# A change to a kernel

A Trainium2 kernel in raw Bass. Each change is traced through the code before it is run; then its result is given, and at the end why.

## The inputs

From the reference program:

~~~python
D_MODEL = 1024
BATCH = 1
SEQ = 1024
DEPTH = 1
HEAD_DIM = 64
N_HEADS = D_MODEL // HEAD_DIM
N_SB_HEADS = N_HEADS // 2
N_DSA_HEADS = N_HEADS - N_SB_HEADS
SB_WIDTH = N_SB_HEADS * HEAD_DIM
DSA_WIDTH = N_DSA_HEADS * HEAD_DIM
MIX_WIDTH = SB_WIDTH + DSA_WIDTH
KV_LORA = D_MODEL // 4
N_IDX_HEADS = 4
IDX_DIM = 64
TOPK_MAX = 256
Q_BLOCK = 128
D_FF = -(-8 * D_MODEL // (3 * 256)) * 256
RMS_EPS = 1e-6
IN_SIZES = (SB_WIDTH, SB_WIDTH, SB_WIDTH,
            DSA_WIDTH, KV_LORA,
            N_IDX_HEADS * IDX_DIM, IDX_DIM,
            N_IDX_HEADS)
IN_COLS = sum(IN_SIZES)
kernel_name = "hybrid_stickbreak_dsa_adaln_block"
_drawn_inputs = setup_inputs
def setup_inputs(seed: int = 0) -> dict:
    key = jax.random.key(seed)
    ks = jax.random.split(key, 20)
    nrm = lambda k, shape, s: jax.random.normal(k, shape, jnp.float32) * s
    gain = lambda k, shape: 1.0 + nrm(k, shape, 0.02)
    L, D = DEPTH, D_MODEL
    return {
        "x": nrm(ks[0], (BATCH, SEQ, D), 1.0),
        "c": nrm(ks[1], (BATCH, D), 1.0),
        "w_mod": nrm(ks[2], (L, D, 6 * D), 0.5 * D ** -0.5),
        "b_mod": nrm(ks[3], (L, 6 * D), 0.02),
        "norm1_gain": gain(ks[4], (L, D)),
        "norm2_gain": gain(ks[5], (L, D)),
        "w_in": nrm(ks[6], (L, D, IN_COLS), D ** -0.5),
        "kv_gain": gain(ks[7], (L, KV_LORA)),
        "w_uk": nrm(ks[8], (L, KV_LORA, HEAD_DIM), KV_LORA ** -0.5),
        "w_uv": nrm(ks[9], (L, KV_LORA, HEAD_DIM), KV_LORA ** -0.5),
        "sb_out_gain": gain(ks[10], (L, SB_WIDTH)),
        "dsa_out_gain": gain(ks[11], (L, DSA_WIDTH)),
        "w_o": nrm(ks[12], (L, MIX_WIDTH, D), MIX_WIDTH ** -0.5),
        "w_gate": nrm(ks[13], (L, D, D_FF), D ** -0.5),
        "w_up": nrm(ks[14], (L, D, D_FF), D ** -0.5),
        "w_down": nrm(ks[15], (L, D_FF, D), D_FF ** -0.5),
        "w_mod_final": nrm(ks[16], (D, 2 * D), 0.5 * D ** -0.5),
        "b_mod_final": nrm(ks[17], (2 * D,), 0.02),
        "final_gain": gain(ks[18], (D,)),
    }
def setup_inputs(seed=0):
    import zlib
    import numpy as np
    out = dict(_drawn_inputs(seed))
    spreads = {}
    factors = {'norm2_gain': 8.0,
     'kv_gain': 8.0,
     'sb_out_gain': 23.408,
     'dsa_out_gain': 24.233,
     'final_gain': 8.796,
     'b_mod_final': 2.94}
    for name, (base, spread) in spreads.items():
        noise = np.random.default_rng([zlib.crc32(name.encode()), seed]).standard_normal(out[name].shape)
        drawn = base * np.exp(spread * noise) if base else spread * noise
        out[name] = __import__('jax').numpy.asarray(drawn.astype(out[name].dtype))
    for name, factor in factors.items():
        out[name] = (out[name] * factor).astype(out[name].dtype)
    return out
~~~

## The kernel

This version passes the check below. Parts that the changes do not touch are left out, as marked.

~~~python
from contextlib import ExitStack
import concourse.bass as bass
from concourse import mybir
F32 = mybir.dt.float32
F32R = mybir.dt.float32r
I32 = mybir.dt.int32
ALU = mybir.AluOpType
ACT = mybir.ActivationFunctionType
AX = mybir.AxisListType
P = 128
SEQ = 1024
D = 1024
NT = SEQ // P
KD = D // P
HD = 64
NH = 8
NPAIR = NH // 2
# ... lines 18 to 24 left out
HALF = SEQ // 2
# ... lines 26 to 32 left out
R_BMOD, R_N1, R_N2, R_KV, R_SBG, R_DG, R_C, R_BF, R_FG = 0, 48, 56, 64, 66, 70, 74, 82, 98
# ... lines 34 to 40 left out
    def sem(self, name):
        self.used.append(self.nc.alloc_semaphore(name=name))
        return self.used[-1]
# ... lines 44 to 49 left out
def sbuf(nc, ctx, name, shape, dt=F32):
    return ctx.enter_context(nc.sbuf_tensor(name, shape, dt))
def psum(nc, ctx, name, shape, dt=F32):
    return ctx.enter_context(nc.psum_tensor(name, shape, dt))
# ... lines 54 to 56 left out
def tile_products(pe, ps, wh, wl, xh, xl, halves=2):
# ... lines 58 to 64 left out
def phase0(nc, k, g, A, base, then):
    at = lambda name, shape, kb, dt=F32, more=0: nc.alloc_sbuf_tensor_at(name, shape, dt, offset=base + 1024 * kb + more)
# ... lines 67 to 154 left out
    def scalar(act):
# ... lines 156 to 165 left out
        def factors(b):
# ... lines 167 to 169 left out
            for t in range(4 * b, 4 * b + 4):
                act.activation(g.b1[:, t:t + 1], ps_m[:, t:t + 1], ACT.Identity, bias=g.cols[:, t:t + 1]).then_inc(ab, 1)
                act.activation(g.a1[:, t:t + 1], ps_m[:, KD + t:KD + t + 1], ACT.Identity, bias=ab1[:, t:t + 1],
                               scale=g.cols[:, R_N1 + t:R_N1 + t + 1]).then_inc(ab, 1)
# ... lines 174 to 288 left out
def phase1(nc, k, g, A, scr, before, load_first_head):
    with ExitStack() as ctx:
# ... lines 291 to 293 left out
        wh = sbuf(nc, ctx, "win_hi", [P, 2, KD, P], F32R)
# ... lines 295 to 379 left out
        def weights_high(act, i, n):
            w = width(n)
            act.wait_ge(raw_loaded[n % 2], i * 8 + 16 * (n // 2 + 1))
            if n == T_IKW:
                act.activation(w2h[:, :, 0:w], raw[:, n % 2, :, 0:w], ACT.Copy).then_inc(whi, 1)
# ... lines 385 to 387 left out
            act.activation(wh[:, n % 2, :, 0:w], raw[:, n % 2, :, 0:w], ACT.Copy).then_inc(whi, 1)
# ... lines 389 to 432 left out
        def sync(sp):
            def store(i, n):
                for x, (part, ready) in enumerate(((evh, hi), (evl, lo))):
                    sp.wait_ge(ready, i + (n + 1))
                    sp.dma_start(scr[bass.ds(i + (n - N1), 1), x].rearrange("a p n -> (a p) n"),
                                 part[:, n % 2].bitcast(F32)).then_inc(spill[n % 2], 16)
# ... lines 439 to 454 left out
            sp.dma_start(wkr[:, :, 0:HD], A["w_uk"][0].rearrange("(t p) n -> p t n", p=P)).then_inc(kvw, 16)
            sp.dma_start(wkr[:, :, HD:P], A["w_uv"][0].rearrange("(t p) n -> p t n", p=P)).then_inc(kvw, 16)
# ... lines 457 to 474 left out
        def scalar(act):
            def evac(i, n, scale):
# ... lines 477 to 480 left out
                act.activation(evf[0:m, n % 2], ps_p[0:m, n % 2], ACT.Copy, scale=scale).then_inc(full, 1)
            def e_hi(i, n, dst=None, again=False):
# ... lines 483 to 486 left out
                act.activation(evh[0:m, n % 2] if dst is None else dst, evf[0:m, n % 2], ACT.Copy).then_inc(hi, 1)
# ... lines 488 to 505 left out
            act.activation(g.wtok[:], ps_s[:, 0, 0:NIH * NT].rearrange("p (a b) -> p a b", b=NIH),
                           ACT.Copy, scale=0.5).then_inc(wtk, 1)
# ... lines 508 to 532 left out
            for t in range(2):
                act.activation(wks[:, t], wkr[:, t], ACT.Copy, scale=g.cols[:, R_KV + t:R_KV + t + 1]).then_inc(kvs, 1)
            act.wait_ge(kvs, 2)
            act.activation(wkh[:], wks[:], ACT.Copy).then_inc(kvh, 1)
# ... lines 537 to 547 left out
            act.activation(ssv[:], ps_s[:, 0, 0:NT], ACT.Copy, scale=1.0 / KV).then_inc(ssn, 1)
# ... lines 549 to 552 left out
            for i in range(NT):
                act.activation(rl[:, 0, P * i:P * i + P], ps_s[:, 1, P * i:P * i + P], ACT.Copy,
                               scale=g.rkv[:, i:i + 1]).then_inc(kvt, 1)
            act.wait_ge(kvt, NT)
            act.activation(g.vd[:, :, 0:HD], rl[:, 0].rearrange("p (b d) -> p b d", b=NT)[:, :, HD:P],
                           ACT.Copy).then_inc(vdc, 1)
# ... lines 559 to 561 left out
            act.activation(rl[0:HD, 1], ps_s[0:HD, 0], ACT.Copy).then_inc(kfl, 1)
            for top in (0, HD):
                act.activation(g.kdh[top:top + HD], ps_s[0:HD, 0], ACT.Copy).then_inc(kdh, 1)
# ... lines 565 to 578 left out
        def gpsimd(pool):
# ... lines 580 to 609 left out
            pool.tensor_tensor(wkl[:], wks[:], wkh[:].bitcast(F32), ALU.subtract).then_inc(kvl, 1)
# ... lines 611 to 615 left out
            pool.tensor_scalar(ssv[:], ssv[:], 1.0, EPS, ALU.mult, ALU.add).then_inc(ssn, 1)
# ... lines 617 to 619 left out
            pool.tensor_copy(g.vd[:, :, HD:P], rl[:, 0].rearrange("p (b d) -> p b d", b=NT)[:, :, HD:P]).then_inc(vdc, 1)
# ... lines 621 to 624 left out
            pool.tensor_tensor(g.kdl[0:HD], rl[0:HD, 1], g.kdh[0:HD].bitcast(F32), ALU.subtract).then_inc(kdl, 1)
# ... lines 626 to 692 left out
        def vector(dve):
# ... lines 694 to 707 left out
            for u, (i, h) in enumerate(units):
# ... lines 709 to 711 left out
                if h == 0:
                    dve.tensor_scalar(s, rl[:, u % 2, 0:w], g.wtok[:, i, 0:1], None, ALU.mult).then_inc(scd, 1)
                else:
                    dve.wait_ge(scd, u)
                    dve.scalar_tensor_tensor(out=s, in0=rl[:, u % 2, 0:w], scalar=g.wtok[:, i, h:h + 1], in1=s,
                                             op0=ALU.mult, op1=ALU.add).then_inc(scd, 1)
# ... lines 718 to 732 left out
            dve.tensor_scalar(key[:, b], cnt[:, b], float(TOPK), -2.0 ** 31, ALU.is_lt, ALU.mult).then_inc(tk, 1)
# ... lines 734 to 817 left out
def attention_plan(heads, lead, extra, slots):
# ... lines 819 to 829 left out
    done_by = [max(n for n, u in enumerate(units) if u[0] == gr) + 1 for gr in range(nr // 4)]
    late = range(slots)
    bank, follows, row_follows, last, used = {}, {}, {}, {}, {}
    for r in range(steps):
# ... lines 834 to 842 left out
        for x, e in enumerate(events):
            among = [soon] if x == 0 and soon in free and len(kept) < len(events) else kept
            bank[e] = min(among, key=lambda b: used.get(b, -1))
            follows[e] = last.get(bank[e])
            last[bank[e]], used[bank[e]] = e, len(bank)
    return rows, units, of_step, end, done_by, bank, follows, row_follows
def attention(nc, k, g, A, scr, p1, base):
    NZ, LEAD, VSTEP = 3, 5, 3
    SBR, SBG, SBP = NH * NT, 2 * NH, NPAIR
    lag = lambda gr: 5 if upper(gr) else 3 if gr < SBG else 2
    def values_at(r):
        return r < SBR and r % (2 * NT) == VSTEP
    def extra(r, end):
        v = [("v", 2 * (r // (2 * NT)) + x) for x in range(2)] if values_at(r) else []
        return v, [("s", gr) for gr in range(SBG, 2 * SBG) if end.get(gr, -99) == r]
    rows, units, of_step, end, done_by, bank, follows, row_follows = attention_plan(2 * NH, LEAD, extra, NZ)
    NR, STEPS = len(rows), len(of_step)
    NB, NPB, NA = 3, 2, 4
    KB = 1024
    at = lambda name, shape, kb, dt=F32, more=0: nc.alloc_sbuf_tensor_at(name, shape, dt, offset=base + KB * kb + more)
# ... lines 863 to 875 left out
    nm, sm, rs = (at(name, [P, SBR], 44, more=256 * x) for x, name in enumerate(("neg_max", "prob_sum", "prob_rsum")))
    qs = [at("d_q_stack0", [P, SEQ], 64, F32R), at("d_q_stack1", [P, SEQ], 45, F32R)]
    wm = at("wmod_c", [P, 2, HALF], 32)
    prod = at("mod_prod_c", [P, HALF], 36)
    spr = at("rsum_spread", [P, 2, HALF], 51)
    with ExitStack() as ctx:
# ... lines 882 to 887 stand in the diff
    wo_loaded = k.sem("wo_loaded")
    v_tr = k.sem("sb_v_transposed")
    v_rdy = k.sem("sb_v_ready")
    z_rdy = k.sem("z_ready")
# ... lines 892 to 897 left out
    tt = k.sem("neg_logits_ready")
# ... lines 899 to 902 left out
    vd = k.sem("o_added")
# ... lines 904 to 907 left out
    olr = k.sem("oT_lo_ready")
    wml = k.sems("wmc_loaded", 2)
    mpr = k.sem("modc_product")
    mad = k.sem("modc_added")
    rc = k.sem("d_rsum_ready")
    sd = k.sem("rsum_spread_done")
# ... lines 914 to 920 stand in the diff
    def by_act(n):
        gr, b = units[n]
        return b % 2 == (0 if upper(gr) or gr < SBG else 1)
    def copied(n):
# ... lines 925 to 930 left out
    def spread(r):
        return [gr for gr in end if gr >= SBG and end[gr] == r]
    def paired(r, steps):
        return [gr for gr in end if gr % 4 >= 2 and end[gr] + lag(gr) + steps == r]
    def squared(r, steps):
        return [gr for gr in range(2 * SBG) if gr in paired(r - (0 if upper(gr) else 2), steps)]
    NMOD, NMODS = KD * (8 - MODB), 10
    def mods_until(r):
        if r <= SBR:
            return NMODS * r // SBR
        return NMODS + (NMOD - NMODS) * min(r - SBR, SBR - 4) // (SBR - 4)
# ... lines 942 to 945 left out
    def squares_added(n):
        return (2 * SBP - 2) * (n // (2 * SBP)) + max(0, n % (2 * SBP) - 2)
    def out_parts(gr):
        stage, pair, G = gr // SBG, gr // 4 % SBP, upper(gr)
        x = slice(HALF * G, HALF * G + HALF)
        hi, lo = ((g.osb_hi, g.osb_lo), (g.od_hi, g.od_lo))[stage]
# ... lines 952 to 964 left out
    def sync(sp):
        def load_mod(n):
# ... lines 967 to 970 left out
            sp.dma_start(wm[:, n % 2], A["w_mod"][0][P * t:P * t + P, col:col + HALF]).then_inc(wml[n % 2], 16)
# ... lines 972 to 986 left out
        for h in range(NH):
# ... lines 988 to 990 left out
            elif h == 1:
                sp.wait_ge(mul, SBR)
# ... lines 993 to 999 left out
            if h == 0:
                sp.wait_ge(z_rdy, SBR)
                sp.wait_ge(v_tr, NH)
            if h < 4:
                sp.dma_start(g.wo_raw[:, h], A["w_o"][0][P * h:P * h + P, :]).then_inc(wo_loaded, 16)
        for n in range(mods_by(2 * NH - 1), NMOD):
            load_mod(n)
        sp.wait_ge(wo_loaded, 16 * 4)
    def scalar(act):
        act.preload_act_table_set("sigmoid_and_others")
        def betas(r):
# ... lines 1011 to 1016 left out
            act.activation(z[:, r % NZ, 0:w], z[:, r % NZ, 0:w], ACT.Sigmoid, scale=-1.0).then_inc(omr, 1)
        betas(0)
        for r in range(STEPS):
            if r + 1 < SBR:
                betas(r + 1)
            if r == SBR:
                act.preload_act_table_set("exp_and_others")
            if SBR < r <= NR:
                y = r - 1
                w, gr = P * (rows[y][1] + 1), y // 4
                p, c = a[gr % 2][:, rows[y][1] % 4, 0:w], 4 * (gr - SBG) + rows[y][1] % 4
                act.wait_ge(tt, y - SBR + 1)
                act.activation(p, p, ACT.Exp, scale=-1.0, bias=nm[:, y - SBR:y - SBR + 1],
                               accum_out=sm[:, c:c + 1]).then_inc(ex, 1)
            if values_at(r):
                y = r // (2 * NT)
                for x in range(2):
                    act.wait_ge(v_tr, 2 * y + x + 1)
                    if y >= 2:
                        act.wait_ge(vd, done_by[4 * y - 5])
# ... lines 1037 to 1042 stand in the diff
                s = slice(left(n), HALF)
                act.wait_ge(td, n + 1)
                if n >= NA:
                    act.wait_ge(vd, n - NA + 1)
                act.activation(aT[:, n % NA, s], place(("u", n))[:, s], ACT.Copy).then_inc(cpa, 1)
            for gr in spread(r):
                d = gr - SBG
                lanes = slice(HD * (gr // 2 % 2), HD * (gr // 2 % 2) + HD)
# ... lines 1051 to 1053 left out
                act.activation(spr[lanes, upper(gr)], place(("s", gr))[lanes], ACT.Copy).then_inc(sc, 1)
            for gr in paired(r, 1):
# ... lines 1056 to 1058 left out
                act.activation(hi[:, pair, x], of[:, G], ACT.Copy).then_inc(ohr, 1)
            for gr in squared(r, 1):
# ... lines 1061 to 1064 left out
                elif squares_added(n):
                    act.wait_ge(sqa, squares_added(n))
                act.activation(sq[:] if pair else g.sqsum[:, stage, x], of[:, G], ACT.Square).then_inc(sqr, 1)
    def gpsimd(pool):
# ... lines 1069 to 1073 left out
        def modulate(n):
# ... lines 1075 to 1080 left out
            pool.tensor_tensor(prod[:] if t else g.macc[c], wm[:, n % 2],
                               g.csil[:, t:t + 1].to_broadcast([P, HALF]), ALU.mult).then_inc(mpr, 1)
# ... lines 1083 to 1086 left out
        for r in range(STEPS):
            gr = r // 4
            if r < SBR:
                w = P * (rows[r][1] + 1)
                pool.wait_ge(scd, r + 1)
                if gr >= 2:
                    pool.wait_ge(td, done_by[gr - 2])
                pool.tensor_tensor(a[gr % 2][:, rows[r][1] % 4, 0:w], bt[:, r % NB, 0:w],
                                   pb[:, r % NPB, SEQ - w + 1:SEQ + 1], ALU.mult).then_inc(mul, 1)
            for n in mods_at(r):
                added += modulate(n)
            for gr in paired(r, 2):
# ... lines 1099 to 1103 left out
                pool.tensor_tensor(lo[:, pair, x], of[:, G], hi[:, pair, x].bitcast(F32), ALU.subtract).then_inc(olr, 1)
# ... lines 1105 to 1110 left out
    def vector(dve):
        dve.wait_ge(cset, 1 + NPB)
        for r in range(STEPS):
            y, gr = r - SBR, r // 4
            if r < SBR:
# ... lines 1116 to 1119 left out
                dve.tensor_tensor_scan(pb[:, r % NPB, SEQ - w:SEQ][:, ::-1], z[:, r % NZ, 0:w][:, ::-1],
                                       zero[:].to_broadcast([P, w]), 1.0, ALU.mult, ALU.add).then_inc(scd, 1)
# ... lines 1122 to 1126 left out
            elif r < NR:
                h, i = rows[y]
                w = P * (i + 1)
                if y == 0:
                    dve.wait_ge(mul, SBR)
                    dve.wait_ge(p1.sl, p1.SL_ALL)
                dve.wait_ge(zr, y + 1)
                dve.wait_ge(td, done_by[gr - 2])
# ... lines 1135 to 1140 stand in the diff
                s = slice(left(n), HALF)
                dve.wait_ge(td, n + 1)
                if n >= NA:
                    dve.wait_ge(vd, n - NA + 1)
                dve.tensor_copy(aT[:, n % NA, s], place(("u", n))[:, s]).then_inc(cpd, 1)
            if y >= 5 and r % 4 == 1 and y // 4 <= SBG:
                d = y // 4 - 1
                dve.wait_ge(ex, 4 * d + 4)
                dve.reciprocal(rs[:, 4 * d:4 * d + 4], sm[:, 4 * d:4 * d + 4]).then_inc(rc, 1)
            for gr in ended(r, 1):
                lanes, G = slice(HD * (gr // 2 % 2), HD * (gr // 2 % 2) + HD), upper(gr)
                dve.wait_ge(vd, done_by[gr])
                if gr >= 4:
                    dve.wait_ge(olr, out_index(gr) - 1)
                    dve.wait_ge(sqr, out_index(gr) - 1)
                if gr < SBG:
                    dve.tensor_copy(of[lanes, G], o[lanes]).then_inc(od, 1)
                else:
                    dve.wait_ge(sc, gr - SBG + 1)
                    dve.tensor_tensor(of[lanes, G], o[lanes], spr[lanes, G], ALU.mult).then_inc(od, 1)
            for gr in paired(r, 2):
                if gr in LASTG:
                    stage, pair, G, x, hi, lo = out_parts(gr)
                    dve.wait_ge(ohr, out_index(gr) + 1)
                    dve.tensor_tensor(lo[:, pair, x], of[:, G], hi[:, pair, x].bitcast(F32), ALU.subtract).then_inc(oll, 1)
            for gr in squared(r, 2):
                if gr in LASTG:
                    stage, pair, G, x, hi, lo = out_parts(gr)
                    dve.wait_ge(sqr, out_index(gr) + 1)
                    if gr == LASTG[0]:
                        dve.wait_ge(sqa, squares_added(2 * 2 * SBP - 1) - 1)
                    dve.tensor_tensor(g.sqsum[:, stage, x], g.sqsum[:, stage, x], sq[:], ALU.add).then_inc(sql, 1)
    def tensor(pe):
        def await_freed(e):
            if e is None:
# ... lines 1176 to 1179 left out
            elif kind == "s":
                pe.wait_ge(sc, n - SBG + 1)
            else:
                pe.wait_ge(*copied(n))
        def logits(r):
# ... lines 1185 to 1195 left out
            if r >= NZ:
                if r - NZ < SBR:
                    pe.wait_ge(scd, r - NZ + 1)
                else:
                    pe.wait_ge(tt, y - NZ + 1)
            await_freed(row_follows.get(r))
            block = slice(P * i, P * i + P)
            for c in range(0, w, HALF):
                x = slice(c, min(c + HALF, w))
# ... lines 1205 to 1218 left out
        def await_place(r, e):
            await_freed(follows[e])
            if r + NZ - 1 < NR and bank[e] == ("z", (r + NZ - 1) % NZ) and r >= 1:
                if r - 1 < SBR:
# ... lines 1223 to 1228 stand in the diff
                pe.wait_ge(v_loaded, 32 * (y + 1))
                for x in range(2):
                    await_place(r, ("v", 2 * y + x))
                    for b in range(4):
                        for part in vt:
                            last = pe.matmul(place(("v", 2 * y + x))[:, P * b:P * b + P],
                                             part[:, P * (4 * x + b):P * (4 * x + b) + P], g.identr[:],
                                             start=(part is vt[0]), stop=(part is vt[1]))
                    last.then_inc(v_tr, 1)
            for n in of_step[r]:
                gr, b = units[n]
                await_place(r, ("u", n))
                if gr < SBG:
                    pe.wait_ge(mul, 4 * gr + 4)
                else:
                    pe.wait_ge(ex, 4 * (gr - SBG) + 4)
                for q in range(left(n) // P, 4):
                    last = pe.transpose(place(("u", n))[:, P * q:P * q + P], a[gr % 2][:, q, P * b:P * b + P], g.ident[:])
# ... lines 1247 to 1252 stand in the diff
                pe.wait_ge(*copied(n))
                if b == 0:
                    if gr < SBG:
                        pe.wait_ge(v_rdy, 2 * (gr // 4) + 2)
                    elif gr == SBG:
# ... lines 1258 to 1260 left out
                v = vs[:, gr // 4 % 2, b] if gr < SBG else g.vd[:, b]
                pe.matmul(o[:, s], v, aT[:, n % NA, s], start=(b == 0), stop=(b == 4 * upper(gr) + 3),
                          skip_group_check=True).then_inc(vd, 1)
            for gr in spread(r):
                d = gr - SBG
                await_freed(follows["s", gr])
                pe.wait_ge(rc, d + 1)
                for b in range(4):
                    last = pe.matmul(place(("s", gr))[:, P * b:P * b + P],
# ... lines 1270 to 1275 stand in the diff
def phase4(nc, ctx, k, g, A, modf, then):
    half = lambda h: slice(HALF * h, HALF * h + HALF)
    NSB, ND4, LEAD = 4, 3, 3
    wh = sbuf(nc, ctx, "wo_hi", [P, KD, D], F32R)
    with ExitStack() as c:
        wl_d = sbuf(nc, c, "wo_lo_d", [P, NPAIR, D], F32R)
    wr_d = sbuf(nc, ctx, "wo_raw_d", [P, NPAIR, D])
    g1 = sbuf(nc, ctx, "gate1", [P, D])
    us = sbuf(nc, ctx, "y_sb", [P, 2, HALF])
    hf = sbuf(nc, ctx, "y_full", [P, 2, HALF])
    yg = sbuf(nc, ctx, "y_gated", [P, 2, HALF])
    rc = sbuf(nc, ctx, "rstd_col", [P, 2 * NT])
# ... lines 1288 to 1290 left out
    fw = nc.alloc_sbuf_tensor_at("wmod_final", [P, NFW, HALF], F32, offset=g.top - 8 * 1024)
    ps_a, ps_b, ps_m = g.ps[:, 0:NSB], g.ps[:, NSB:NSB + ND4], g.ps[:, NSB + ND4]
    x_loaded = k.sems("x1_loaded", NT)
    wod_loaded = k.sems("wo_d_loaded", NPAIR)
# ... lines 1295 to 1300 stand in the diff
    var = k.sem("var_ready")
    rsd = k.sem("rstd_ready")
    mbs = k.sem("mod2_biased")
    gbr = k.sem("gates_ready")
    yam = k.sem("y_sb_summed")
    ybm = k.sem("y_d_summed")
    ysc = k.sem("y_sb_scaled")
# ... lines 1308 to 1316 left out
    NF, FY = 4 * KD, 8
    STEP_T = {(1, 10): 0, (0, 10): 1, (1, 11): 2, (0, 11): 3, (1, 12): 4, (0, 12): 5, (1, 13): 6, (0, 13): 7}
    AFTER_COPY = {11: (0,), 12: (1, 2), 13: (3, 4), 14: (5, 6), 15: (7,)}
    def final_steps(n):
# ... lines 1321 to 1335 stand in the diff
        def load_final(f):
            c, t = f // KD, f % KD
            if f >= NFW:
                sp.wait_ge(fmd, f - NFW + 1)
            if f >= KD and t == NFW - 1:
                sp.dma_start(modf[:, half(c - 1)], fa[:]).then_inc(fmo, 16)
            sp.dma_start(fw[:, f % NFW], A["w_mod_final"][P * t:P * t + P, half(c)]).then_inc(fwl[f % NFW], 16)
        for n in range(NY):
# ... lines 1344 to 1348 left out
            if n == NY - LEAD - 1:
                then.first_raw(sp)
            if n % 2:
                then.spill(sp, n // 2)
    def scalar(act):
# ... lines 1354 to 1361 stand in the diff
                act.wait_ge(s2, i)
# ... lines 1363 to 1369 stand in the diff
            if n % 2 and n >= 3:
                squares((n - 3) // 2)
            for t in AFTER_COPY.get(n, ()):
                then.modulate(act, t)
            if n == NY - 2:
                then.first_highs(act, P_A11)
        then.first_highs(act, P_A12)
        for i in range(4, 7):
# ... lines 1378 to 1383 stand in the diff
        pool.wait_ge(s2, 4)
        pool.tensor_scalar(g.rstd2[:, 0:4], g.ss2[:, 0:4], 1.0 / D, EPS, ALU.mult, ALU.add).then_inc(v2, 1)
        pool.wait_ge(v2, 1)
        pool.tensor_tensor(g.rstd2[:, 0:4], g.rstd2[:, 0:4], g.nhalf[:, 0:4], ALU.pow).then_inc(rs2, 1)
        def late_rstd(first, last, count):
            pool.wait_ge(s2, last)
            i = slice(first, last)
            pool.tensor_scalar(g.rstd2[:, i], g.ss2[:, i], 1.0 / D, EPS, ALU.mult, ALU.add).then_inc(v2, 1)
# ... lines 1392 to 1398 left out
    def tensor(pe):
        def y_sb(n):
            i, c = n // 2, n % 2
            b = slice(P * i, P * i + P)
            if n >= NSB:
                pe.wait_ge(ysc, n - NSB + 1)
            for parts in (("hh", "lh"), ("hl",)):
                for t in range(NPAIR):
# ... lines 1407 to 1414 stand in the diff
        def y_d(n):
            i, c = n // 2, n % 2
            b = slice(P * i, P * i + P)
            if n >= ND4:
                pe.wait_ge(yfr, n - ND4 + 1)
            for parts in (("hh", "lh"), ("hl",)):
                for t in range(NPAIR):
                    for part in parts:
                        x = g.od_lo if part == "lh" else g.od_hi
                        w = w_lo(NPAIR + t) if part == "hl" else wh[:, NPAIR + t]
                        if n == 0:
                            pe.wait_ge(wlr if part == "hl" else whr, NPAIR + t + 1)
                        m = pe.matmul(ps_b[:, n % ND4], x[:, t, b], w[:, half(c)], start=(t == 0 and part == "hh"),
                                      stop=(t == NPAIR - 1 and part == "hl"))
# ... lines 1429 to 1436 left out
        def columns():
            pe.wait_ge(var, 1)
            for n in range(2 * KD):
                c = 2 * NT + n
                m = pe.matmul(ps_m[:, c:c + 1], g.macc[2 + n // 4][:, P * (n % 4):P * (n % 4) + P],
                              g.ones[:, 0:1], start=False, stop=True, skip_group_check=True)
# ... lines 1443 to 1454 stand in the diff
            if n + LEAD < NY:
                y_sb(n + LEAD)
            if (1, n) in STEP_T:
                then.transposes(pe, STEP_T[1, n])
# ... lines 1459 to 1463 left out
            if n in (2, 5):
                pe.wait_ge(mbs, 1)
                if n == 5:
                    pe.wait_ge(gbr, 3)
# ... lines 1468 to 1477 stand in the diff
        def final_step(n):
            c, t = n // KD, n % KD
            dve.wait_ge(fwl[n % NFW], 16 * (n // NFW + 1))
            if t == 0:
                if c:
                    dve.wait_ge(fmo, 16 * c)
                ins = dve.tensor_scalar(fa[:], fw[:, n % NFW], g.csil[:, 0:1], None, ALU.mult)
            else:
                dve.wait_ge(fmd, n)
                ins = dve.scalar_tensor_tensor(out=fa[:], in0=fw[:, n % NFW], scalar=g.csil[:, t:t + 1],
                                               in1=fa[:], op0=ALU.mult, op1=ALU.add)
            ins.then_inc(fmd, 1)
        for t in range(NPAIR):
            w_low(t)
        dve.wait_ge(sqm, 1)
        dve.tensor_scalar(rc[:], ps_m[:, 0:2 * NT], 1.0 / (NH * HD), EPS, ALU.mult, ALU.add).then_inc(var, 1)
# ... lines 1494 to 1496 left out
        for t in range(NPAIR, KD):
            w_low(t)
        dve.wait_ge(rsd, 1)
        for n in range(NY):
# ... lines 1501 to 1504 left out
            dve.wait_ge(ysc, n + 1)
            dve.wait_ge(ybm, n + 1)
            dve.scalar_tensor_tensor(out=hf[:, n % 2], in0=ps_b[:, n % ND4], scalar=rc[:, NT + i:NT + i + 1],
                                     in1=us[:, n % 2], op0=ALU.mult, op1=ALU.add).then_inc(yfr, 1)
            if n == 1:
                dve.wait_ge(colm, 1)
                dve.tensor_tensor(mb[:], ps_m[:, 2 * NT:2 * NT + 2 * KD], g.cols[:, 24:40], ALU.add).then_inc(mbs, 1)
                dve.wait_ge(mbs, 1)
                dve.tensor_copy(g.b2[:], mb[:, 0:8]).then_inc(mbs, 1)
                dve.scalar_tensor_tensor(out=g.a2[:], in0=mb[:, 8:16], scalar=1.0, in1=g.cols[:, R_N2:R_N2 + 8],
                                         op0=ALU.add, op1=ALU.mult).then_inc(mbs, 1)
# ... lines 1516 to 1518 left out
            dve.tensor_tensor(yg[:, n % 2], hf[:, n % 2], g1[:, half(c)], ALU.mult).then_inc(ygr, 1)
# ... lines 1520 to 1527 left out
    p.yam, p.yfr, p.ysc, p.x1r, p.s2, p.rs2, p.fmd, p.fmo, p.ybm = yam, yfr, ysc, x1r, s2, rs2, fmd, fmo, ybm
    p.NY, p.NF = NY, NF
# ... lines 1530 to 1538 left out
        self.at = {job: q for q, job in enumerate(self.order)}
# ... lines 1540 to 1545 left out
def phase5(nc, k, g, A, out, modf, p4, then):
# ... lines 1547 to 1564 left out
    hh, hl = {}, {}
    hh[P_A11], hh[P_S1] = (interleaved(f"h2_b11_t1_hi{x}", 32, x, F32R) for x in range(2))
    hl[P_A11], hl[P_S1] = (interleaved(f"h2_b11_t1_lo{x}", 48, x, F32R) for x in range(2))
    hh[P_A12], hh[P_S3] = (interleaved(f"h2_b21_t3_hi{x}", 72, x, F32R) for x in range(2))
    hl[P_A12], hl[P_S3] = (interleaved(f"h2_b21_t3_lo{x}", 88, x, F32R) for x in range(2))
    hh[P_S2], hl[P_S2] = plain(low, "h2_t2_hi", 16, F32R), plain(high, "h2_t2_lo", 16, F32R)
    hh[P_A22], hl[P_A22] = plain(low, "h2_t4_hi", 24, F32R), plain(high, "h2_t4_lo", 8, F32R)
    hh[P_S4], hl[P_S4] = plain(low, "h2_b22_hi", 32, F32R), plain(low, "h2_b22_lo", 40, F32R)
# ... lines 1573 to 1681 left out
    def part(m, x):
        t = 0 if x == P_A11 else 4
        return raw[m % 2][:, t:t + 4, P * (x == P_A22):P * (x == P_A22) + P]
    def entry(q):
        return q % NRAW
    w = [A[n][0].rearrange("(t p) n -> p t n", p=P) for n in ("w_gate", "w_up")]
    def issue_raw(sp, m):
# ... lines 1689 to 1695 stand in the diff
        sp.wait_ge(p4.x1r, 2 * i + 2)
        sp.dma_start(x1_s[i], g.x1[:, i]).then_inc(x1_out[i // 4], 16)
    def modulate(act, n):
        h, t = n // KD, n % KD
        dst = ((f_b11, f_t4), (f_t3, f_b22))[h][t // 4]
        if n == 0:
            act.wait_ge(p4.fmo, 64)
        act.wait_ge(tr, n + 1)
        act.activation(dst[t % 4 // 2][:, t % 2], ps[:, tbank(n)], ACT.Identity, bias=g.b2[:, t:t + 1],
                       scale=g.a2[:, t:t + 1]).then_inc(hfr, 1)
    def w_hi(act, m, x):
# ... lines 1707 to 1712 left out
        else:
            act.wait_ge(raw_loaded[m % 2], 16 * (m // 2 + 1))
            src = part(m, x)
        act.activation(sh[slot(m, x)][:], src, ACT.Copy).then_inc(whi, 1)
    def w_lo_pool(pool, m, x):
        q = J.at[m, x]
        pool.wait_ge(whi, q + 1)
        src = sf[slot(m, x)][:] if x in SUMS else part(m, x)
        if x == P_S3 or x == P_S4:
            pool.wait_ge(sums, sums_through(m, x))
        pool.tensor_tensor(sl[slot(m, x)][:], src, sh[slot(m, x)][:].bitcast(F32), ALU.subtract).then_inc(wlp, 1)
    def transposes(pe, n):
        h, t = n // KD, n % KD
        pe.wait_ge(xha if h else xhd, 4)
        if h:
            pe.wait_ge(hfr, max(KD, n - 3))
            pe.wait_ge(p4.yfr, p4.NY)
            pe.wait_ge(p4.ysc, p4.NY)
# ... lines 1731 to 1736 left out
    def early_xhat(dve, i):
        dve.wait_ge(p4.rs2, 1)
        dve.wait_ge(x1_out[0], 16 * 4)
        dve.tensor_scalar(g.x1[:, i], g.x1[:, i], g.rstd2[:, i:i + 1], None, ALU.mult).then_inc(xhd, 1)
    def late_xhat(act, i):
        act.wait_ge(p4.rs2, {4: 2, 5: 2, 6: 3, 7: 4}[i])
        if i == 4:
            act.wait_ge(p4.ybm, p4.NY)
        act.activation(xh[i // 2 - 2][:, i % 2], g.x1[:, i], ACT.Copy, scale=g.rstd2[:, i:i + 1]).then_inc(xha, 1)
    def split(dve, x, f, pc, full, at_):
        dve.wait_ge(hfr, full)
        dve.tensor_copy(hh[x][pc][:], f[pc][:]).then_inc(hid, 1)
        dve.wait_ge(hid, at_)
        dve.tensor_tensor(hl[x][pc][:], f[pc][:], hh[x][pc][:].bitcast(F32), ALU.subtract).then_inc(lod, 1)
    def sync(sp):
# ... lines 1752 to 1807 left out
        for q in range(NRAW, NSTEP):
# ... lines 1809 to 1811 left out
            if q == 2 * NPR + NSLOT:
                sp.wait_ge(u2n, 4)
                sp.wait_ge(p4.fmo, 64)
                sp.dma_start(mfin[:], modf.rearrange("p (c n) -> p c n", c=4)).then_inc(mfl, 16)
                sp.dma_start(brow[:], A["b_mod_final"].unsqueeze(0).partition_broadcast(P)).then_inc(ab_loaded, 16)
                sp.dma_start(fg[:], A["final_gain"].unsqueeze(0).partition_broadcast(P)).then_inc(ab_loaded, 16)
# ... lines 1818 to 1821 left out
    def scalar(act):
        def t_hi(x, f, ready, first=False):
            for pc in range(2):
                if ready or first:
                    act.wait_ge(tsm, ready + pc + 1)
                act.activation(hh[x][pc][:], f[pc][:], ACT.Copy).then_inc(hia, 1)
        def copy_p1(m):
# ... lines 1829 to 1831 left out
            act.activation(p1[:, m % 2], bank(m, X), ACT.Copy).then_inc(p1r, 1)
# ... lines 1833 to 1841 left out
        def d_hi(q):
# ... lines 1843 to 1847 left out
            act.activation(bh[q % NSLOT][:], braw[entry(q)][:], ACT.Copy).then_inc(dhi, 1)
        act.wait_ge(p4.fmd, p4.NF)
# ... lines 1850 to 1913 left out
        for q in range(4, NSTEP):
            d_hi(q)
            if q == NPR + NSLOT - 2:
                act.wait_ge(bdone, NPR)
                for b in range(4):
                    act.activation(p1d[:, b], ps[:, b], ACT.Copy).then_inc(pcd, 1)
# ... lines 1920 to 1925 left out
    def gpsimd(pool):
        def wd_sums(n):
            pool.wait_ge(wd_loaded, 16 * n + 16)
            pool.tensor_tensor(wdr[:, 0], wdr[:, 1], wdr[:, 0], ALU.subtract).then_inc(wts, 1)
            pool.wait_ge(wts, 4 * n + 1)
            pool.tensor_tensor(wdr[:, 1], wdr[:, 3], wdr[:, 1], ALU.subtract).then_inc(wts, 1)
            pool.wait_ge(wts, 4 * n + 2)
            pool.tensor_tensor(wdr[:, 3], wdr[:, 3], wdr[:, 0], ALU.subtract).then_inc(wts, 1)
            pool.wait_ge(wts, 4 * n + 3)
            pool.tensor_tensor(wdr[:, 2], wdr[:, 2], wdr[:, 3], ALU.subtract).then_inc(wts, 1)
        def d_lo(q):
            pool.wait_ge(dhi, q + 1)
            pool.tensor_tensor(bl[q % NSLOT][:, 1], braw[entry(q)][:, 1], bh[q % NSLOT][:, 1].bitcast(F32),
                               ALU.subtract).then_inc(dlw, 1)
# ... lines 1940 to 1954 left out
        for i in range(NT):
            pool.wait_ge(sq, i + 1)
            s = slice(i, i + 1)
            pool.tensor_scalar(ssf[:, s], ssf[:, s], 1.0 / D, EPS, ALU.mult, ALU.add).then_inc(sfn, 1)
            pool.wait_ge(sfn, i + 1)
            pool.tensor_tensor(rf[:, s], ssf[:, s], g.nhalf[:, 0:1], ALU.pow).then_inc(rfr, 1)
    def tensor(pe):
# ... lines 1962 to 2003 left out
        pe.wait_ge(p4.ysc, p4.NY)
        product(0, P_A11)
        pe.wait_ge(p4.yfr, p4.NY)
# ... lines 2007 to 2063 left out
    def vector(dve):
        def t_sum(out_, a, b, pc, full=0, before=0):
# ... lines 2066 to 2069 left out
            dve.tensor_tensor(out_[pc][:], a[pc][:], b[pc][:], ALU.subtract).then_inc(tsm, 1)
        def t_lo(x, f, pc, his):
            dve.wait_ge(hia, his)
            dve.tensor_tensor(hl[x][pc][:], f[pc][:], hh[x][pc][:].bitcast(F32), ALU.subtract).then_inc(lod, 1)
# ... lines 2074 to 2093 left out
        def w_lo(m, x):
            dve.wait_ge(whi, J.at[m, x] + 1)
            if x in SUMS:
                dve.wait_ge(sums, sums_through(m, {P_S1: P_S2, P_S2: P_S4}.get(x, x)))
            s = slot(m, x)
            src = sf[s][:] if x in SUMS else part(m, x)
            dve.tensor_tensor(sl[s][:], src, sh[s][:].bitcast(F32), ALU.subtract).then_inc(wld, 1)
# ... lines 2101 to 2107 left out
        def finish(m, c):
# ... lines 2109 to 2114 left out
            if m % 2:
# ... lines 2116 to 2118 left out
                dve.tensor_tensor(dst, dst, sg[:, c], ALU.mult).then_inc(mulr, 1)
        def first_act(n):
# ... lines 2121 to 2128 left out
            dve.tensor_tensor(acts[:, S_A11], bank(m, X), sg[:, 0], ALU.mult).then_inc(mulr, 1)
        def act_sums(n):
            dve.wait_ge(mulr, 4 * n + 3)
            dve.tensor_tensor(acts[:, S_S1], acts[:, S_A21], acts[:, S_A22], ALU.add).then_inc(asm, 1)
            dve.tensor_tensor(acts[:, S_S3], acts[:, S_A11], acts[:, S_A21], ALU.subtract).then_inc(asm, 1)
            dve.wait_ge(asm, 4 * n + 2)
            dve.tensor_tensor(acts[:, S_S2], acts[:, S_S1], acts[:, S_A11], ALU.subtract).then_inc(asm, 1)
        def last_act_sum(n):
            dve.wait_ge(mulr, 4 * n + 4)
            dve.wait_ge(asm, 4 * n + 3)
            dve.tensor_tensor(acts[:, S_S4], acts[:, S_A12], acts[:, S_S2], ALU.subtract).then_inc(asm, 1)
        def d_lo(q):
            dve.wait_ge(dhi, q + 1)
            dve.tensor_tensor(bl[q % NSLOT][:, 0], braw[entry(q)][:, 0], bh[q % NSLOT][:, 0].bitcast(F32),
                              ALU.subtract).then_inc(dla, 1)
# ... lines 2144 to 2322 left out
def emit(nc, A, out):
    with ExitStack() as ctx:
        k = Sems(nc)
        scr = nc.dram_tensor("scr_qkv", [16, 2, P, SEQ], F32, kind="Internal").ap()
        modf = nc.dram_tensor("scr_mod_final", [P, 2 * D], F32, kind="Internal").ap()
# ... lines 2328 to 2331 left out
        g.cols = sbuf(nc, ctx, "cols", [P, P])
# ... lines 2333 to 2337 left out
        with ExitStack() as co:
            co.enter_context(nc.sbuf_tensor("right_pad", [P, 40], F32, side="right"))
            g.top = nc.sbuf_top
            right = lambda name, shape, dt=F32: co.enter_context(nc.sbuf_tensor(name, shape, dt, side="right"))
            early = right("mod_acc_early", [P, 4, 512])
            g.macc = [early[:, c] for c in range(4)]
            with ExitStack() as c03:
# ... lines 2345 to 2379 left out
                with ExitStack() as c:
                    g.wo_lo = c.enter_context(nc.sbuf_tensor("wo_lo_sb", [P, NPAIR, D], F32R, side="right"))
# ... lines 2382 to 2417 left out
            p4 = phase4(nc, co, k, g, A, modf, then)
# ... lines 2419 to 2459 left out
~~~

## The check

Each version is built for the chip and then run in the instruction-level simulator with its race detector on. The run must end, and the outputs must be finite and agree with the reference within bounds. A version can fail by a data race, a semaphore race, a deadlock, NaN or inf, wrong values, a read of memory that it has not written, or a refusal by the build. The simulator fills memory that was never written with NaN and refuses most reads of bytes that still belong to an earlier tile. The race detector takes semaphore waits and drains, with what follows from them, as order. Queue order serves between TensorE's matmuls and transposes, except in the row-tile case below; on another engine it does not order a compute instruction's write after an earlier compute instruction's read, whatever the distance. It also counts as data races, when nothing orders them, two engines on one PSUM bank and 32-partition quadrant, reads included; two matmuls from different row tiles of one tiling mode into one bank and quadrant; and two Pool instructions in which different Q7 cores both read or both write the same 16 partitions, the cores being counted from each operand's start partition. A wait on an engine's compute instruction covers its earlier compute instructions. Most reads of SBUF or PSUM bytes last written under another tensor's name are refused, padding included.

## Change 1, to the kernel above

~~~diff
--- before.py
+++ after.py
@@ -882,6 +882,7 @@
         z = psum(nc, ctx, "ps_z", [P, NZ, SEQ])
         tr = psum(nc, ctx, "ps_at", [P, HALF])
         o = psum(nc, ctx, "ps_o", [P, HALF])
+    g.woh = at("wo_hi_first", [P, NPAIR, HALF], 56, F32R)
     loaded = k.sems("sb_loaded", 2)
     v_loaded = k.sem("sb_v_loaded")
     d_loaded = k.sems("d_loaded", 2)
@@ -914,7 +915,12 @@
     sc = k.sem("rsum_spread_copied")
     oll = k.sem("oT_lo_last_ready")
     sql = k.sem("o_sq_last_added")
+    wohr = k.sem("wo_first_hi_ready")
+    wolr = k.sem("wo_first_lo_ready")
+    yf = k.sem("y_first_summed")
     LASTG = (2 * SBG - 2, 2 * SBG - 1)
+    WOR = SBR + 6 * NT
+    FIRSTY = LEAD + NR - 2
     def place(e):
         kind, x = bank[e]
         return z[:, x, HALF:SEQ] if kind == "z" else tr[:]
@@ -1037,6 +1043,12 @@
                     act.activation(vs[:, y % 2, 4 * x:4 * x + 4, :],
                                    place(("v", 2 * y + x)).rearrange("p (b d) -> p b d", b=4),
                                    ACT.Copy).then_inc(v_rdy, 1)
+            if 0 <= r - WOR < NPAIR:
+                t = r - WOR
+                act.wait_ge(wo_loaded, 16 * NPAIR)
+                act.wait_ge(vd, done_by[SBG - 1])
+                act.activation(g.woh[:, t], g.wo_raw[:, t, 0:HALF], ACT.Copy,
+                               scale=g.cols[:, R_SBG + t:R_SBG + t + 1]).then_inc(wohr, 1)
             for n in of_step[r]:
                 if not by_act(n):
                     continue
@@ -1135,6 +1147,12 @@
                 dve.tensor_tensor_reduce(a[gr % 2][:, i % 4, 0:w], z[:, r % NZ, 0:w], g.score[:, soff(i):soff(i + 1)],
                                          g.nslope[:, h:h + 1], 3e38, ALU.add, ALU.min,
                                          nm[:, y:y + 1]).then_inc(tt, 1)
+            if 0 <= r - WOR < NPAIR:
+                t = r - WOR
+                dve.wait_ge(wohr, t + 1)
+                dve.scalar_tensor_tensor(out=g.wo_lo[:, t, 0:HALF], in0=g.wo_raw[:, t, 0:HALF],
+                                         scalar=g.cols[:, R_SBG + t:R_SBG + t + 1], in1=g.woh[:, t].bitcast(F32),
+                                         op0=ALU.mult, op1=ALU.subtract).then_inc(wolr, 1)
             for n in of_step[r]:
                 if by_act(n):
                     continue
@@ -1223,6 +1241,16 @@
                     pe.wait_ge(scd, r)
                 else:
                     pe.wait_ge(tt, r - SBR)
+        def first_y(i):
+            b = slice(P * i, P * i + P)
+            pe.wait_ge(wolr, NPAIR)
+            pe.wait_ge(tt, SBR)
+            pe.wait_ge(olr, 2 * SBP)
+            for t in range(NPAIR):
+                for x, w in ((g.osb_hi, g.woh), (g.osb_lo, g.woh), (g.osb_hi, g.wo_lo)):
+                    last = pe.matmul(z[:, i, 0:HALF], x[:, t, b], w[:, t, 0:HALF],
+                                     start=(t == 0 and x is g.osb_hi and w is g.woh), stop=(t == NPAIR - 1 and w is g.wo_lo))
+            last.then_inc(yf, 1)
         for r in range(STEPS):
             if values_at(r):
                 y = r // (2 * NT)
@@ -1247,6 +1275,8 @@
                 last.then_inc(td, 1)
             if r + NZ - 1 < NR:
                 logits(r + NZ - 1)
+            if r == FIRSTY:
+                first_y(0)
             for n in of_step[r - 1] if r >= 1 else ():
                 gr, b = units[n]
                 s = slice(left(n), HALF)
@@ -1270,6 +1300,8 @@
                                      rs[:, 4 * d + b:4 * d + b + 1].to_broadcast([P, P]), g.ident[:],
                                      start=True, stop=True)
                 last.then_inc(sd, 1)
+        first_y(1)
+        pe.wait_ge(yf, 2)
     p = Programs(sync, scalar, gpsimd, tensor, vector)
     p.load_head = load_head
     return p
@@ -1295,6 +1327,7 @@
     bias_loaded = k.sem("gate_bias_loaded")
     whr = k.sem("wo_hi_ready")
     wlr = k.sem("wo_lo_ready")
+    whc = k.sem("wo_hi_first_copied")
     sqm = k.sem("o_sq_summed")
     colm = k.sem("mod2_summed")
     gsm = k.sem("gates_summed")
@@ -1321,15 +1354,20 @@
         return range(NF * n // FY, NF * (n + 1) // FY) if n < FY else ()
     xb = A["x"][0].rearrange("(i p) d -> i p d", p=P)
     NY = 2 * NT
+    def columns_left(t):
+        return slice(HALF if t < NPAIR else 0, D)
+    def yam_at(n):
+        return {0: 0, 1: 1, 2: 0}.get(n, n - 1)
     def w_raw(t):
         return g.wo_raw[:, t] if t < NPAIR else wr_d[:, t - NPAIR]
     def w_lo(t):
         return g.wo_lo[:, t] if t < NPAIR else wl_d[:, t - NPAIR]
     def sync(sp):
+        for t in range(NPAIR):
+            sp.dma_start(wr_d[:, t], A["w_o"][0][P * (NPAIR + t):P * (NPAIR + t) + P, :]).then_inc(wod_loaded[t], 16)
+        sp.wait_ge(whc, NPAIR)
         sp.dma_start(g1[:], A["b_mod"][0:1, 2 * D:3 * D].partition_broadcast(P)).then_inc(bias_loaded, 16)
         sp.dma_start(g.g2[:], A["b_mod"][0:1, 5 * D:6 * D].partition_broadcast(P)).then_inc(bias_loaded, 16)
-        for t in range(NPAIR):
-            sp.dma_start(wr_d[:, t], A["w_o"][0][P * (NPAIR + t):P * (NPAIR + t) + P, :]).then_inc(wod_loaded[t], 16)
         for i in range(NT):
             sp.dma_start(g.x1[:, i], xb[i]).then_inc(x_loaded[i], 16)
         sp.wait_ge(colm, 1)
@@ -1354,8 +1392,8 @@
         for t in range(KD):
             if t >= NPAIR:
                 act.wait_ge(wod_loaded[t - NPAIR], 16)
-            c = (R_SBG if t < NPAIR else R_DG) + t % NPAIR
-            act.activation(wh[:, t], w_raw(t), ACT.Copy, scale=g.cols[:, c:c + 1]).then_inc(whr, 1)
+            c, s = (R_SBG if t < NPAIR else R_DG) + t % NPAIR, columns_left(t)
+            act.activation(wh[:, t, s], w_raw(t)[:, s], ACT.Copy, scale=g.cols[:, c:c + 1]).then_inc(whr, 1)
         def squares(i):
             act.wait_ge(x1r, 2 * i + 2)
             if i >= 1:
@@ -1363,7 +1401,10 @@
             act.activation(g.sqsum[:, 0], g.x1[:, i], ACT.Square, accum_out=g.ss2[:, i:i + 1]).then_inc(s2, 1)
         act.wait_ge(rsd, 1)
         for n in range(NY):
-            act.wait_ge(yam, n + 1)
+            if n == 0:
+                act.wait_ge(whc, NPAIR)
+            if yam_at(n):
+                act.wait_ge(yam, yam_at(n))
             if n >= 2:
                 act.wait_ge(yfr, n - 1)
             act.activation(us[:, n % 2], ps_a[:, n % NSB], ACT.Copy, scale=rc[:, n // 2:n // 2 + 1]).then_inc(ysc, 1)
@@ -1378,6 +1419,8 @@
             then.late_xhat(act, i)
         squares(NT - 1)
     def gpsimd(pool):
+        for t in range(NPAIR):
+            pool.tensor_copy(wh[:, t, 0:HALF], g.woh[:, t]).then_inc(whc, 1)
         pool.wait_ge(var, 1)
         pool.tensor_tensor(rc[:, 0:NT], rc[:, 0:NT], g.nhalf[:], ALU.pow)
         pool.tensor_tensor(rc[:, NT:2 * NT], rc[:, NT:2 * NT], g.nhalf[:], ALU.pow).then_inc(rsd, 1)
@@ -1407,8 +1450,10 @@
                     for part in parts:
                         x = g.osb_lo if part == "lh" else g.osb_hi
                         w = w_lo(t) if part == "hl" else wh[:, t]
-                        if n < 2:
+                        if n == 1:
                             pe.wait_ge(wlr if part == "hl" else whr, t + 1)
+                        elif n == NSB and part == "hh":
+                            pe.wait_ge(whc, t + 1)
                         m = pe.matmul(ps_a[:, n % NSB], x[:, t, b], w[:, half(c)], start=(t == 0 and part == "hh"),
                                       stop=(t == NPAIR - 1 and part == "hl"))
             m.then_inc(yam, 1)
@@ -1443,12 +1488,10 @@
             m.then_inc(colm, 1)
         def gates(c, ps):
             pe.matmul(ps, g.ones[:], g.macc[c], start=True, stop=True).then_inc(gsm, 1)
-        y_sb(0)
         sums()
         y_sb(1)
         gates(0, ps_b[:, 0])
         gates(1, ps_b[:, 1])
-        y_sb(2)
         columns()
         pe.wait_ge(gbr, 2)
         for n in range(NY):
@@ -1468,10 +1511,10 @@
                 gates(6 + n // 5, ps_m)
     def vector(dve):
         def w_low(t):
-            c = (R_SBG if t < NPAIR else R_DG) + t % NPAIR
+            c, s = (R_SBG if t < NPAIR else R_DG) + t % NPAIR, columns_left(t)
             dve.wait_ge(whr, t + 1)
-            dve.scalar_tensor_tensor(out=w_lo(t), in0=w_raw(t), scalar=g.cols[:, c:c + 1],
-                                     in1=wh[:, t].bitcast(F32), op0=ALU.mult, op1=ALU.subtract).then_inc(wlr, 1)
+            dve.scalar_tensor_tensor(out=w_lo(t)[:, s], in0=w_raw(t)[:, s], scalar=g.cols[:, c:c + 1],
+                                     in1=wh[:, t, s].bitcast(F32), op0=ALU.mult, op1=ALU.subtract).then_inc(wlr, 1)
         def gate(n, x, c, ps):
             dve.wait_ge(gsm, n + 1)
             dve.tensor_tensor(x[:, half(c)], ps, x[:, half(c)], ALU.add).then_inc(gbr, 1)
@@ -1689,7 +1732,7 @@
         c = 2 * P * (m // 2)
         sp.dma_start(raw[m % 2][:], w[m % 2][:, :, c:c + 2 * P]).then_inc(raw_loaded[m % 2], 16)
     def first_raw(sp):
-        sp.wait_ge(p4.yam, p4.NY)
+        sp.wait_ge(p4.yam, p4.NY - 2)
         issue_raw(sp, 0)
         issue_raw(sp, 1)
     def spill(sp, i):
~~~

### Trace

1. The hunks, in order.
- Attention allocation: new `g.woh`, `[P, 4, 512]` F32R, 8 KiB per partition at base+56 KiB.
- New semaphores `wohr`, `wolr`, `yf`, and the constants `WOR`, `FIRSTY`.
- ScalarE loop: `g.woh[:, t]` from `g.wo_raw[:, t, 0:HALF]`, for r = WOR..WOR+3.
- VectorE loop: `g.wo_lo[:, t, 0:HALF]`.
- TensorE: `first_y(i)` writes `z[:, i, 0:HALF]`; it is called with 0 at `FIRSTY` and with 1 after the loop, then `pe.wait_ge(yf, 2)`.
- phase4: semaphore `whc`, helpers `columns_left` and `yam_at`; the `wr_d` loads move ahead of the gate loads, which now wait on `whc`.
- ScalarE phase4: `wh` narrowed for t < 4; waits on `yam` recounted; a `whc` wait at n = 0.
- Pool phase4: four copies from `g.woh` into `wh[:, t, 0:HALF]`.
- TensorE phase4: waits of `y_sb` changed; the calls `y_sb(0)` and `y_sb(2)` removed.
- VectorE phase4: `w_low` narrowed.
- phase5: `first_raw` waits for `NY - 2`.

2. Place of `g.woh`. It takes 56..64 KiB. Printed neighbours are `spr` at 51..55, `qs[1]` at 45..49 and `qs[0]` from 64, so none overlaps. The allocations on lines 863 to 875 are left out. The ScalarE write waits `vd >= done_by[SBG - 1]`, the end of the stick-breaking stage, which covers a tensor used only in that stage. The printed lines show no conflict.

3. The weight split. WOR = 64 + 48 = 112, so r = 112..115 give t = 0..3. ScalarE waits `wo_loaded` 64, all four loads, then raises `wohr` to t+1. VectorE waits `wohr, t + 1`, reads `g.woh` and `g.wo_raw`, writes `g.wo_lo` and raises `wolr`. Each value is awaited by its own count, and no other line increments these semaphores. The operands are SBUF, the scalar is `[P, 1]`, and the low part equals raw*scale - high. This closes.

4. Could `first_y(0)` overwrite logits? NR = 128 and FIRSTY = 5 + 128 - 2 = 131. The last `logits(r + 2)` is issued at r = 125. `pe.wait_ge(tt, SBR)` waits for 64, and VectorE gives one `tt` for each of rows 64..127, so every read of z by the reduction is over. The places for transposes in z are `z[:, x, HALF:SEQ]`, banks 1, 3 and 5 of z; `first_y` uses banks 0 and 2. Each is a whole 2 KiB bank, with one start flag at t = 0 on the first product and none later. Three products for each of four t make 12 matmuls, as in the old `y_sb`. The accumulation closes.

5. Could the wait hang? `tt` 64 is issued by VectorE at r = 127, and the units it serves before that belong to steps TensorE reached before 131. `olr >= 8` is raised by Pool for the eight first-stage halves; the last two groups of all are excluded from Pool, but they are second stage. `wolr` 4 comes at r = 115. All three have producers ahead of step 131, and TensorE's own step 131 does not feed them. No cycle appears.

6. phase4 counts. `y_sb` now runs for n = 1, 3, 4, ..., 15: 14 increments of `yam`. `yam_at(1)` = 1, `yam_at(3)` = 2, `yam_at(4)` = 3, `yam_at(15)` = 14. `first_raw` waits 14. For n = 0 and n = 2 the products come from `first_y`, tokens 0..127 and 128..255, columns 0..511, as i = n // 2 and c = 0 require. `yam_at(2)` is 0, so no new wait is issued there. The counts agree.

7. phase4 weights. `y_sb(1)` and `y_sb(3)` use columns 512..1023, which `whr` and `wlr` cover. `y_sb(4)` is the first to use `wh[:, t, 0:HALF]`; it waits `whc, t + 1` on the "hh" pass. Its low weights were written in attention, and TensorE already waited `wolr` 4. ScalarE's first `us` write waits `whc` 4, and the VectorE writes of `hf` and `yg` follow `ysc`, so reuse of those bytes stays behind the copies. `rc` is written without that wait; with equal bases it would start at 64 KiB, just past `g.woh`, but the base of phase4 is not printed. The gate loads wait `whc`, and Pool issues the copies before any wait of its own, so no hang follows.

8. Who wrote what ScalarE reads at n = 0? The line is `act.activation(us[:, n % 2], ps_a[:, n % NSB], ACT.Copy, ...)`, with `ps_a = g.ps[:, 0:NSB]`. Before the change `y_sb(0)` wrote `ps_a[:, 0]`, the same tensor. That call is removed, and the only remaining writer of this product is `pe.matmul(z[:, i, 0:HALF], ...)`, where `z = psum(nc, ctx, "ps_z", [P, NZ, SEQ])`.

9. Could `z` and `g.ps` be one tensor? `z` takes 6 banks, `tr` and `o` one each, which makes all 8 banks of the 16 KiB PSUM partition the Trainium skill states. They are allocated inside a `with ExitStack() as ctx:` that closes before `g.woh` is set. phase4 uses `g.ps` as banks 0..3 for `ps_a`, 4..6 for `ps_b` and 7 for `ps_m`, so `g.ps` spans the same 8 banks and must be another allocation. Its line is left out, but the explicit `"ps_z"` tensor cannot be a slice of it.

10. Following the data: bank 0 receives 128 x 512 floats under "ps_z" from `first_y(0)`, and bank 2 the same from `first_y(1)`. Between that and ScalarE's n = 0 read, no printed phase4 instruction writes `ps_a[:, 0]`: `y_sb(1)` goes to bank 1, `gates` to `ps_b` and `sums` to the other printed places. `y_sb(4)` rewrites bank 0 only after `ysc` 1. So n = 0 reads, under the name of `g.ps`, bytes last written under "ps_z". The check refuses exactly such a read. On hardware the bits would be correct, since PSUM keeps its data, but the check goes by name. The SBUF hand-over does not share this: `g.woh` is written and read through one handle.

11. Ordering of that read: it follows `rsd`, which follows `var`, which follows `sqm` from TensorE's phase4 program, issued after `pe.wait_ge(yf, 2)`. There is no race; only ownership is at fault.

12. Weighing: synchronisation, counts and arithmetic close on the printed lines. The hand-over of banks 0 and 2 from `ps_z` to `g.ps` occurs on every schedule and comes at the first `us` evacuation. The forecast is a refused read there; the remaining doubt is the unprinted allocation of `g.ps`.

Verdict before the run: it reads memory that it has not written, or goes out of bounds (chance of passing: 27 in 100).

### Result

The version read memory that it had not written, or went out of bounds.

~~~text
RuntimeError: Attempt to read data for psum tensor ps_out (id: 8) accessed memory that's potentially conflicting with
  - ps_z (line 53, 
~~~

## Trying a fix

Step 10 found it: `ps_out` (id 8) fits `g.ps`, read at n = 0 over `ps_z` bytes; the message is cut after `line 53`. n = 2 repeats it. Read both through `z`. Also, `sums()` lost its preceding `wlr` waits, and Pool's copies into `wh` wait for nothing.

~~~diff
--- before.py
+++ after.py
@@ -884,4 +884,5 @@
         o = psum(nc, ctx, "ps_o", [P, HALF])
     g.woh = at("wo_hi_first", [P, NPAIR, HALF], 56, F32R)
+    g.z_first = z
     loaded = k.sems("sb_loaded", 2)
     v_loaded = k.sem("sb_v_loaded")
@@ -1408,5 +1409,6 @@
             if n >= 2:
                 act.wait_ge(yfr, n - 1)
-            act.activation(us[:, n % 2], ps_a[:, n % NSB], ACT.Copy, scale=rc[:, n // 2:n // 2 + 1]).then_inc(ysc, 1)
+            y = g.z_first[:, n // 2, 0:HALF] if n in (0, 2) else ps_a[:, n % NSB]
+            act.activation(us[:, n % 2], y, ACT.Copy, scale=rc[:, n // 2:n // 2 + 1]).then_inc(ysc, 1)
             if n % 2 and n >= 3:
                 squares((n - 3) // 2)
@@ -1421,4 +1423,5 @@
     def gpsimd(pool):
         for t in range(NPAIR):
+            pool.wait_ge(whr, t + 1)
             pool.tensor_copy(wh[:, t, 0:HALF], g.woh[:, t]).then_inc(whc, 1)
         pool.wait_ge(var, 1)
@@ -1489,6 +1492,6 @@
         def gates(c, ps):
             pe.matmul(ps, g.ones[:], g.macc[c], start=True, stop=True).then_inc(gsm, 1)
+        y_sb(1)
         sums()
-        y_sb(1)
         gates(0, ps_b[:, 0])
         gates(1, ps_b[:, 1])
~~~

Banks 0 and 2 are now read under the name that wrote them; `y_sb(4)` and `y_sb(6)` still wait for `ysc` before rewriting them. With `y_sb(1)` first, `sums()` again follows `whr` 4 and `wlr` 4. Pool's wait needs ScalarE alone, which needs no `whc` there, so no cycle arises. Counts are unchanged. The doubt is unprinted waits on `yam` and unprinted SBUF neighbours of `g.woh` and `wh`. Chance of passing: 71 in 100.

The patched version passed the check.

The run confirms that both reads through `z` pass; the patched version was not run on a chip. That handle mends the naming. The added order, `whr` before Pool's copies and `y_sb(1)` before `sums()`, was not tested alone, and its need was guessed from left-out lines, so it may exceed what is needed. If `ps_z` and `ps_out` start at the same bank, as the trace takes them to, ScalarE reads the same bytes as before, so the new handle satisfies the check and changes nothing in what a chip would read.

## Why change 1 failed

The rule that decides the case is in the check's description: most reads of SBUF or PSUM bytes last written under another tensor's name are refused, whatever the bank and the waits, and ScalarE's read at n = 0 is one of them. Before the change, `y_sb(0)` and `y_sb(2)` wrote through `ps_a`, the handle that ScalarE reads, so name and writer agreed.

On a chip the read would likely be right, since the PSUM page has data stay until overwritten and no printed line overwrites banks 0 and 2 first; not run.

The trace in hindsight. The forecast was right, and steps 8, 9 and 10 decided it: the removed writer, the count of eight banks on each side, and the name rule. Recounted: 14 `yam` increments, 12 matmuls per `first_y`, FIRSTY 131. The message settles the doubt of steps 9 and 12: the tensor read is distinct from `ps_z`. Step 2 rested on left-out allocations, step 11 on left-out TensorE lines, and step 7 left the base of phase4 open. No step asked what orders `sums()` once `y_sb(0)` and its `whr` and `wlr` waits are gone, or what Pool's writes into `wh` follow, so step 12 claimed more than was shown when it said that synchronisation closes. The patched version keeps the place of `g.woh` and passes, but it adds order around the copies and `sums()`, so its pass does not show whether the order in steps 7 and 11 sufficed without it.

To carry over. When a change makes a result be written under another tensor's name, in PSUM or in SBUF, check that each later read goes through the tensor under whose name the bytes were last written, not only that the addresses and the waits agree.
